# Expert phase: bias rows loaded once and spread across partitions on GpSimd, second-block gathers made conditional, and the Pool queue's list loads and waits rearranged

A Trainium2 kernel in raw Bass, reviewed for correctness before it was run.

## The reference

~~~python
import math
import jax, jax.numpy as jnp
from jax import lax
import numpy as np
D_MODEL = 1024
BATCH = 1
SEQ = 1024
DEPTH = 1
N_MEM = 256
D_MIX = D_MODEL
D_RNN = D_MIX // 2
RNN_HEADS = 8
RNN_HEAD_DIM = D_RNN // RNN_HEADS
CONV_WIDTH = 4
LRU_C = 8.0
D_POOL = D_MIX // 4
POOL_WINDOWS = (2, 4, 8, 16)
POOL_GROUPS = len(POOL_WINDOWS)
POOL_GROUP_DIM = D_POOL // POOL_GROUPS
MAX_WINDOW = max(POOL_WINDOWS)
D_XATTN = D_MIX // 4
XATTN_HEADS = 4
XATTN_HEAD_DIM = D_XATTN // XATTN_HEADS
D_IN = 2 * D_RNN + D_POOL + D_XATTN
N_EXPERTS = 32
TOP_K = 4
D_FF = D_MODEL
SWIGLU_ALPHA = 1.702
SWIGLU_LIMIT = 7.0
MOE_BLOCK = 128
RMS_EPS = 1e-6
kernel_name = "hymba_rglru_pool_memxattn_moe"
def rmsnorm(x, g):
    xf = x.astype(jnp.float32)
    y = xf * lax.rsqrt(jnp.mean(xf * xf, axis=-1, keepdims=True) + RMS_EPS)
    return (y * g.astype(jnp.float32)).astype(x.dtype)
def causal_depthwise_conv(u, w, b):
    y = lax.conv_general_dilated(
        u, w[:, None, :].astype(u.dtype), window_strides=(1,),
        padding=[(CONV_WIDTH - 1, 0)],
        dimension_numbers=("NWC", "WIO", "NWC"),
        feature_group_count=u.shape[-1])
    return y + b.astype(u.dtype)
def rg_lru(u, w_a, b_a, w_i, b_i, lam):
    B, S, C = u.shape
    uh = u.reshape(B, S, RNN_HEADS, RNN_HEAD_DIM)
    r = jax.nn.sigmoid(jnp.einsum("bshi,hij->bshj", uh, w_a).reshape(B, S, C) + b_a)
    i = jax.nn.sigmoid(jnp.einsum("bshi,hij->bshj", uh, w_i).reshape(B, S, C) + b_i)
    log_a = -LRU_C * r.astype(jnp.float32) * jax.nn.softplus(-lam.astype(jnp.float32))
    a = jnp.exp(log_a)
    mult = jnp.sqrt(jnp.maximum(-jnp.expm1(2.0 * log_a), 0.0))
    is_start = (jnp.arange(S) == 0)[None, :, None]
    mult = jnp.where(is_start, 1.0, mult)
    bx = mult * (i * u).astype(jnp.float32)
    def combine(left, right):
        a1, b1 = left
        a2, b2 = right
        return a1 * a2, a2 * b1 + b2
    _, h = lax.associative_scan(combine, (a, bx), axis=1)
    return h.astype(u.dtype)
def multiscale_pool(u, w_pool, scale):
    B, S, _ = u.shape
    uf = u.astype(jnp.float32).reshape(B, S, POOL_GROUPS, POOL_GROUP_DIM)
    csum = jnp.cumsum(uf, axis=1)
    cpad = jnp.pad(csum, ((0, 0), (MAX_WINDOW, 0), (0, 0), (0, 0)))
    pos = jnp.arange(1, S + 1, dtype=jnp.float32)[None, :, None]
    outs = []
    for g, w in enumerate(POOL_WINDOWS):
        prev = cpad[:, MAX_WINDOW - w: MAX_WINDOW - w + S, g]
        mean = (csum[:, :, g] - prev) / jnp.minimum(pos, float(w))
        outs.append(mean - uf[:, :, g])
    d = jnp.stack(outs, axis=2).astype(u.dtype)
    y = jnp.einsum("bsgi,gij->bsgj", d, w_pool).reshape(B, S, D_POOL)
    return y * scale
def memory_cross_attention(q, mem_n, w_mem_kv):
    B, S, _ = q.shape
    kv = mem_n @ w_mem_kv
    k, v = jnp.split(kv, 2, axis=-1)
    qh = q.reshape(B, S, XATTN_HEADS, XATTN_HEAD_DIM)
    kh = k.reshape(B, -1, XATTN_HEADS, XATTN_HEAD_DIM)
    vh = v.reshape(B, -1, XATTN_HEADS, XATTN_HEAD_DIM)
    s = jnp.einsum("bshd,bmhd->bhsm", qh, kh).astype(jnp.float32) * (XATTN_HEAD_DIM ** -0.5)
    p = jax.nn.softmax(s, axis=-1).astype(vh.dtype)
    o = jnp.einsum("bhsm,bmhd->bshd", p, vh)
    return o.reshape(B, S, D_XATTN)
def moe_ffn(x, w_router, b_router, w_gu, b_gu, w_down, b_down):
    B, S, D = x.shape
    T = B * S
    TK = T * TOP_K
    xt = x.reshape(T, D)
    logits = (xt @ w_router + b_router).astype(jnp.float32)
    top_vals, top_idx = lax.top_k(logits, TOP_K)
    gates = jax.nn.softmax(top_vals, axis=-1)
    flat_e = top_idx.reshape(-1).astype(jnp.int32)
    flat_tok = jnp.arange(TK, dtype=jnp.int32) // TOP_K
    order = jnp.argsort(flat_e, stable=True)
    sorted_e = flat_e[order]
    sorted_tok = flat_tok[order]
    sorted_gate = gates.reshape(-1)[order]
    counts = jnp.bincount(flat_e, length=N_EXPERTS)
    padded = ((counts + MOE_BLOCK - 1) // MOE_BLOCK) * MOE_BLOCK
    pad_end = jnp.cumsum(padded)
    pad_start = pad_end - padded
    start = jnp.cumsum(counts) - counts
    dest = pad_start[sorted_e] + (jnp.arange(TK, dtype=jnp.int32) - start[sorted_e])
    n_blocks = (TK + N_EXPERTS * (MOE_BLOCK - 1) + MOE_BLOCK - 1) // MOE_BLOCK
    n_pad = n_blocks * MOE_BLOCK
    buf_tok = jnp.full((n_pad,), T, jnp.int32).at[dest].set(sorted_tok)
    buf_gate = jnp.zeros((n_pad,), jnp.float32).at[dest].set(sorted_gate)
    block_start = jnp.arange(n_blocks, dtype=jnp.int32) * MOE_BLOCK
    block_e = jnp.minimum(jnp.searchsorted(pad_end, block_start, side="right"), N_EXPERTS - 1)
    xpad = jnp.concatenate([xt, jnp.zeros((1, D), xt.dtype)], axis=0)
    def expert_block(args):
        e, tok = args
        xb = xpad[tok]
        gu = xb @ w_gu[e] + b_gu[e]
        g, up = jnp.split(gu, 2, axis=-1)
        g = jnp.minimum(g, SWIGLU_LIMIT)
        up = jnp.clip(up, -SWIGLU_LIMIT, SWIGLU_LIMIT)
        glu = g * jax.nn.sigmoid(g * SWIGLU_ALPHA)
        return ((up + 1.0) * glu) @ w_down[e] + b_down[e]
    yb = lax.map(expert_block, (block_e, buf_tok.reshape(n_blocks, MOE_BLOCK)))
    y = yb.reshape(n_pad, D) * buf_gate[:, None].astype(yb.dtype)
    out = jnp.zeros((T + 1, D), yb.dtype).at[buf_tok].add(y)[:T]
    return out.reshape(B, S, D)
def setup_inputs(seed: int = 0) -> dict:
    key = jax.random.key(seed)
    ks = jax.random.split(key, 24)
    f32 = jnp.float32
    L = DEPTH
    def nrm(k, shape, scale):
        return jax.random.normal(k, shape, f32) * scale
    a_c = jax.random.uniform(ks[9], (L, D_RNN), f32, 0.9, 0.999)
    a0 = a_c ** (1.0 / LRU_C)
    lru_lambda = jnp.log(a0) - jnp.log1p(-a0)
    return {
        "x": nrm(ks[0], (BATCH, SEQ, D_MODEL), 1.0),
        "mem": nrm(ks[1], (BATCH, N_MEM, D_MODEL), 1.0),
        "norm_mix_g": 1.0 + nrm(ks[2], (L, D_MODEL), 0.02),
        "w_in": nrm(ks[3], (L, D_MODEL, D_IN), D_MODEL ** -0.5),
        "conv_w": nrm(ks[4], (L, CONV_WIDTH, D_RNN), CONV_WIDTH ** -0.5),
        "conv_b": nrm(ks[5], (L, D_RNN), 0.01),
        "w_rg_a": nrm(ks[6], (L, RNN_HEADS, RNN_HEAD_DIM, RNN_HEAD_DIM), RNN_HEAD_DIM ** -0.5),
        "b_rg_a": nrm(ks[7], (L, D_RNN), 0.01),
        "w_rg_i": nrm(ks[8], (L, RNN_HEADS, RNN_HEAD_DIM, RNN_HEAD_DIM), RNN_HEAD_DIM ** -0.5),
        "b_rg_i": nrm(ks[10], (L, D_RNN), 0.01),
        "lru_lambda": lru_lambda,
        "w_pool": nrm(ks[11], (L, POOL_GROUPS, POOL_GROUP_DIM, POOL_GROUP_DIM), POOL_GROUP_DIM ** -0.5),
        "pool_scale": 1.0 + nrm(ks[12], (L, D_POOL), 0.1),
        "mem_norm_g": 1.0 + nrm(ks[13], (L, D_MODEL), 0.02),
        "w_mem_kv": nrm(ks[14], (L, D_MODEL, 2 * D_XATTN), D_MODEL ** -0.5),
        "w_out": nrm(ks[15], (L, D_MIX, D_MODEL), D_MIX ** -0.5),
        "norm_ffn_g": 1.0 + nrm(ks[16], (L, D_MODEL), 0.02),
        "w_router": nrm(ks[17], (L, D_MODEL, N_EXPERTS), D_MODEL ** -0.5),
        "b_router": nrm(ks[18], (L, N_EXPERTS), 0.01),
        "w_gu": nrm(ks[19], (L, N_EXPERTS, D_MODEL, 2 * D_FF), D_MODEL ** -0.5),
        "b_gu": nrm(ks[20], (L, N_EXPERTS, 2 * D_FF), 0.01),
        "w_down": nrm(ks[21], (L, N_EXPERTS, D_FF, D_MODEL), D_FF ** -0.5),
        "b_down": nrm(ks[22], (L, N_EXPERTS, D_MODEL), 0.01),
        "final_norm_g": 1.0 + nrm(ks[23], (D_MODEL,), 0.02),
    }
def reference(x, mem, norm_mix_g, w_in, conv_w, conv_b, w_rg_a, b_rg_a, w_rg_i, b_rg_i,
              lru_lambda, w_pool, pool_scale, mem_norm_g, w_mem_kv, w_out, norm_ffn_g,
              w_router, b_router, w_gu, b_gu, w_down, b_down, final_norm_g):
    for l in range(DEPTH):
        h = rmsnorm(x, norm_mix_g[l])
        proj = h @ w_in[l]
        u_rnn = proj[..., :D_RNN]
        g_rnn = proj[..., D_RNN:2 * D_RNN]
        u_pool = proj[..., 2 * D_RNN:2 * D_RNN + D_POOL]
        q_mem = proj[..., 2 * D_RNN + D_POOL:]
        y_rnn = rg_lru(causal_depthwise_conv(u_rnn, conv_w[l], conv_b[l]),
                       w_rg_a[l], b_rg_a[l], w_rg_i[l], b_rg_i[l], lru_lambda[l])
        y_rnn = y_rnn * jax.nn.gelu(g_rnn)
        y_pool = multiscale_pool(u_pool, w_pool[l], pool_scale[l])
        y_mem = memory_cross_attention(q_mem, rmsnorm(mem, mem_norm_g[l]), w_mem_kv[l])
        mixed = jnp.concatenate([y_rnn, y_pool, y_mem], axis=-1)
        x = x + mixed @ w_out[l]
        x = x + moe_ffn(rmsnorm(x, norm_ffn_g[l]), w_router[l], b_router[l],
                        w_gu[l], b_gu[l], w_down[l], b_down[l])
    return rmsnorm(x, final_norm_g)
_drawn_inputs = setup_inputs
def setup_inputs(seed=0):
    import zlib
    import numpy as np
    out = dict(_drawn_inputs(seed))
    spreads = {}
    factors = {'b_rg_a': 52.001,
     'b_rg_i': 31.595,
     'mem_norm_g': 4.605,
     'b_gu': 8.0,
     'b_down': 8.0,
     'final_norm_g': 8.448,
     'b_router': 2.97}
    for name, (base, spread) in spreads.items():
        noise = np.random.default_rng([zlib.crc32(name.encode()), seed]).standard_normal(out[name].shape)
        drawn = base * np.exp(spread * noise) if base else spread * noise
        out[name] = __import__('jax').numpy.asarray(drawn.astype(out[name].dtype))
    for name, factor in factors.items():
        out[name] = (out[name] * factor).astype(out[name].dtype)
    return out
~~~

## The kernel before

This version passed the check below.

Parts that the change does not touch are left out, as marked.

~~~python
import concourse.bass as bass
import numpy as np
from concourse import mybir
from contextlib import ExitStack
F32 = mybir.dt.float32
F32R = mybir.dt.float32r
I32 = mybir.dt.int32
U32 = mybir.dt.uint32
ALU = mybir.AluOpType
ACT = mybir.ActivationFunctionType
AX = mybir.AxisListType
P = 128
SEQ, D = 1024, 1024
TT, KT = SEQ // P, D // P
HALF = 512
N_MEM = 256
MT = N_MEM // P
D_RNN, D_POOL, D_XATTN = 512, 256, 256
D_IN = 2 * D_RNN + D_POOL + D_XATTN
RT, PT_ = D_RNN // P, D_POOL // P
CONV = 4
POOL_WINDOWS = (2, 4, 8, 16)
PAD = max(POOL_WINDOWS)
HEADS, HD = 4, 64
E, TOPK = 32, 4
FF = D
EPS = 1e-6
LRU_C = 8.0
SWIGLU_ALPHA, SWIGLU_LIMIT = 1.702, 7.0
UNIT = 256
CAP = SEQ
UNITS_PER_E = CAP // UNIT
DUMP = P
ROWS = SEQ + DUMP
GU_CH, DN_CH = 4, 2
CH = GU_CH + DN_CH
HALFK = KT // 2
RAW = 4
SPLIT = 6
AHEAD = SPLIT // 2
V_CONVW, V_CONVB, V_BA, V_BI, V_LAM, V_PS, V_GMIX, V_GMEM, V_N = 0, 16, 20, 24, 28, 32, 34, 42, 50
def hold(eng, sem, value, held):
    eng.wait_ge(sem, value)
    eng.sem_inc(held, 1)
def ring_value(item, slots):
    return 16 * (item // slots + 1)
def mixer_phase(nc, dram, scratch, shared):
    ctx = ExitStack()
    with ctx:
        def sb(name, shape, dt=F32):
            return ctx.enter_context(nc.sbuf_tensor(name, shape, dt))
        def sem(name):
            return ctx.enter_context(nc.semaphore(name))
# ... lines 54 to 135 left out
        NORMED = TT + MT
        NPROJ = D_IN // P
        PROJ = [c for r in range(RT) for c in (r, RT + r)] + list(range(2 * RT, NPROJ))
        block = ctx.enter_context(nc.Block("mixer"))
        @block.sync
        def _(sp):
# ... lines 142 to 156 left out
            for item in range(3, NORMED):
                sp.wait_ge(xT_ready, item - 2)
                load_rows(item)
                if item == 4:
# ... lines 161 to 164 left out
            for n in range(3, NPROJ):
                sp.wait_ge(proj_ready, 2 * (n - 2))
                load_w_in(n)
                if n == 3:
                    for item in range(NORMED, NORMED + 3):
                        sp.wait_ge(xT_ready, item - 2)
                        load_rows(item)
                if n >= 4 and n < 4 + RAW:
# ... lines 173 to 175 left out
            sp.wait_ge(rnn_done, RT)
            sp.dma_start(g2_row, dram["norm_ffn_g"][0:1, :].broadcast_to([P, D])).then_inc(gain_in, 16)
            for t in range(TT):
                sp.wait_ge(h2_done, t + 1)
                sp.dma_start(scratch["acc"][t * P:(t + 1) * P, :], x2[t % 2]).then_inc(stored[t % 2], 16)
                sp.dma_start(scratch["h2"][t * P:(t + 1) * P, :], h2[t % 2]).then_inc(stored[t % 2], 16)
                if t + 3 < TT:
                    sp.wait_ge(x2_done, t + 1)
# ... lines 184 to 189 left out
        def _(pool):
# ... lines 191 to 223 left out
            for first, n, w in maps:
                pairs = w.rearrange("(c two) i j -> two i c j", two=2)
                pool.dma_start(blockdiag[0:HD, first:first + n, 0:HD], pairs[0]).then_inc(bd_in, 16)
                pool.dma_start(blockdiag[HD:P, first:first + n, HD:P], pairs[1]).then_inc(bd_in, 16)
            pool.memset(r_pad, 0.0).then_inc(zero_set, 1)
            pool.memset(i_pad[:, 0:PAD], 0.0).then_inc(pads_zero, 1)
# ... lines 230 to 233 left out
            pool.wait_ge(zero_set, 3)
            pool.dma_start(scratch["acc"][SEQ:ROWS, :], r_pad[:, 0:D]).then_inc(zero_out, 16)
            pool.dma_start(scratch["h2"][SEQ:ROWS, :], r_pad[:, 0:D]).then_inc(zero_out, 16)
            pool.dma_start(scratch["table"].rearrange("(p s) w -> p s w", p=P), empty[:, :, :]).then_inc(table_set, 16)
            pool.dma_start(w_r_sb[:, :, :], dram["w_router"][0].rearrange("(k p) n -> p k n", p=P)).then_inc(router_in, 16)
            pool.dma_start(b_r_row[:, :], dram["b_router"][0:1, :].broadcast_to([P, E])).then_inc(router_in, 16)
            pool.wait_ge(table_set, 16)
            for t in range(TT):
                pool.wait_ge(slot_done, t + 1)
                for j in range(TOPK):
                    pool.indirect_dma_start(
                        out=scratch["table"], out_offset=bass.IndirectOffsetOnAxis(ap=sloti[:, t, j:j + 1], axis=0),
                        in_=entry[:, t, j, :], in_offset=None).then_inc(scattered, 16)
        @block.scalar
        def _(act):
# ... lines 249 to 347 left out
            for t in range(TT):
                act.wait_ge(x2_done, t + 1)
                if t >= 2:
                    act.wait_ge(stored[t % 2], 32 * (t // 2))
                nc.scalar.activation(h2[t % 2], x2[t % 2], ACT.Square, accum_out=ss2[:, t % 2:t % 2 + 1]).then_inc(ss2_done, 1)
                act.wait_ge(ms2_done, t + 1)
                nc.scalar.activation(sd2[:, t % 2:t % 2 + 1], ms2[:, t % 2:t % 2 + 1], ACT.Sqrt).then_inc(sd2_done, 1)
# ... lines 355 to 362 left out
        def _(dve):
# ... lines 364 to 368 left out
            V = nc.vector
# ... lines 370 to 372 left out
            def row_scale(s):
                dve.wait_ge(sd_done, s + 1)
                link(V.reciprocal(rs[:, s:s + 1], sd[:, s:s + 1]))
                V.tensor_scalar(rows[:, s % 3, :], rows[:, s % 3, :], rs[:, s:s + 1], None, ALU.mult).then_inc(xn_done, 1)
            def mean_square(s):
                dve.wait_ge(ss_done, s + 1)
                V.tensor_scalar(ms[:, s:s + 1], ss[:, s:s + 1], 1.0 / D, EPS, ALU.mult, ALU.add).then_inc(ms_done, 1)
            def xT_evac(s):
                dve.wait_ge(xT_ready, s + 1)
                gain = V_GMIX if s < TT else V_GMEM
                for b in range(2):
# ... lines 384 to 410 left out
            link(V.scalar_tensor_tensor(t_, y, 0.0, p_, ALU.max, ALU.add))
            V.tensor_scalar(lam[:, 7, :], t_, -LRU_C / 2, None, ALU.mult).then_inc(lam_done, 1)
            dve.wait_ge(consts, 8)
            for j in range(PT_):
# ... lines 415 to 448 left out
            for j in range(PT_):
                dve.wait_ge(pu_done, 2 * j + 2)
                W = PAD + SEQ
# ... lines 452 to 471 left out
            def soft_max(t):
# ... lines 473 to 475 left out
                link(V.tensor_reduce(mx[:, 0, :], bank(4 + 2 * (t % 2), 2).rearrange("p b (h m) -> p (b h) m", h=2),
                                     AX.X, ALU.max))
                V.tensor_scalar(mx[:, 1, :], mx[:, 0, :], -(HD ** -0.5), None, ALU.mult).then_inc(nmax_done, 1)
                dve.wait_ge(exp_done, HEADS * (t + 1))
                link(V.reciprocal(mx[:, 3, :], mx[:, 2, :]))
# ... lines 481 to 499 left out
            def norm(t):
# ... lines 501 to 505 left out
                if t >= 2:
                    dve.wait_ge(h2T_ready, t - 1)
                V.scalar_tensor_tensor(h2[i], x2[i], rs2[:, i:i + 1], g2_row, ALU.mult, ALU.mult).then_inc(h2_done, 1)
            def pick(t):
                dve.wait_ge(logits_ready, t + 1)
                link(V.tensor_tensor(logits[:, :], bank(6)[:, 0, 0:E], b_r_row[:, :], ALU.add))
                link(V.max(top8[:, :], logits[:, :]))
                V.tensor_scalar(small[:, 48:49], top8[:, 0:1], -1.0, None, ALU.mult).then_inc(top_done, 1)
                link(V.max_index(idx8[:, :], top8[:, :], logits[:, :]))
                link(V.tensor_copy(idxf[:, :], idx8[:, 0:TOPK]))
# ... lines 516 to 559 left out
            link(V.tensor_scalar(ucol[:, 8:9], left, float(P), None, ALU.is_gt))
            link(V.tensor_scalar(ucol[:, 6:7], expert, float(E - 1), None, ALU.min))
            link(V.scalar_tensor_tensor(row0, expert, float(UNITS_PER_E), b_, ALU.mult, ALU.add))
            link(V.tensor_scalar(ucol[:, 7:8], row0, float(E * UNITS_PER_E - 1), None, ALU.min))
            link(V.tensor_scalar(ucol[:, 7:8], ucol[:, 7:8], float(UNIT), None, ALU.mult))
            V.tensor_copy(ucol[:, 9:10], end[:, E - 1:E]).then_inc(ucol_done, 1)
            dve.wait_ge(utab_ready, 1)
            link(V.tensor_copy(utab[0:1, :], bank(6)[0:1, 0, :]))
        @block.tensor
        def _(pe):
            T = nc.tensor
# ... lines 571 to 573 left out
            for s in range(NORMED):
# ... lines 575 to 577 left out
                for k in range(KT):
                    last = T.transpose(bank(4 + 2 * (s % 2) + k // 4)[:, 0, (k % 4) * P:(k % 4 + 1) * P],
                                       rows[:, s % 3, k * P:(k + 1) * P], ident[:, :])
                last.then_inc(xT_ready, 1)
            def project(n):
                pe.wait_ge(w_in_in[n % 3], ring_value(n, 3))
# ... lines 584 to 689 left out
            def route(t):
# ... lines 691 to 695 left out
                for k in range(KT):
                    last = T.transpose(bank(4 + k // 4)[:, 0, (k % 4) * P:(k % 4 + 1) * P],
                                       h2[t % 2][:, k * P:(k + 1) * P], ident[:, :])
                last.then_inc(h2T_ready, 1)
                pe.wait_ge(h2T_done, 2 * (t + 1))
# ... lines 701 to 726 left out
            last.then_inc(utab_ready, 1)
def load_half(sp, dram, shared, expert, j):
    at = bass.ds(expert, 1) if not isinstance(expert, int) else slice(expert, expert + 1)
    c, h = j // 2, j % 2
    ks = slice(h * HALFK, (h + 1) * HALFK)
    slot, signal = shared["raw"][:, j % RAW, :, :], shared["raw_in"][j % RAW]
    if c < GU_CH:
        w = dram["w_gu"][0, at].rearrange("a (k p) n -> p (a k) n", p=P)
        q = FF // GU_CH
        for g in range(2):
            lo = g * FF + c * q
            sp.dma_start(slot[:, :, g * q:(g + 1) * q], w[:, ks, lo:lo + q]).then_inc(signal, 16)
    else:
# ... lines 740 to 744 left out
def expert_phase(nc, dram, scratch, shared):
    ctx = ExitStack()
    with ctx:
        def sb(name, shape, dt=F32):
            return ctx.enter_context(nc.sbuf_tensor(name, shape, dt))
        def sem(name):
            return ctx.enter_context(nc.semaphore(name))
        raw, utab, ps, raw_in = shared["raw"], shared["utab"], shared["ps"], shared["raw_in"]
        w_hi = sb("w_hi", [P, SPLIT, HALFK, HALF], F32R)
        w_lo = sb("w_lo", [P, SPLIT, HALFK, HALF], F32R)
        x_rows = sb("x_rows", [P, 2, D])
        xT_hi = sb("xT_hi", [P, KT, UNIT], F32R)
        xT_lo = sb("xT_lo", [P, KT, UNIT], F32R)
        hT_hi = sb("hT_hi", [P, KT, UNIT], F32R)
        hT_lo = sb("hT_lo", [P, KT, UNIT], F32R)
        y = sb("y", [P, 2, D])
        b_gu_row = sb("b_gu_row", [P, 2, FF])
        b_dn_row = sb("b_dn_row", [P, D])
        gu = sb("gu", [P, 2, 2, HALF])
        sg = sb("sg", [P, 2, 2, HALF // 2])
        next_list = sb("next_list", [P, 2, 2], I32)
        this_list = sb("this_list", [P, 2, 2], I32)
        stand_in = sb("stand_in", [1, 2], I32)
        ident = sb("ident2", [P, P])
        hi_done, lo_done, mm_done, acc_free = (sem(n) for n in ("hi_done", "lo_done", "mm_done", "acc_free"))
        gmin_done, sig_done, h_done, pool_step = (sem(n) for n in ("gmin_done", "sig_done2", "h_done", "pool_step2"))
        hT_ready, hT_hi_done, hT_lo_done = (sem(n) for n in ("hT_ready", "hT_hi_done", "hT_lo_done"))
        xT_ready, xT_hi_done, xT_lo_done = (sem(n) for n in ("xT_ready2", "xT_hi_done", "xT_lo_done"))
        y_biased, y_gated = sem("y_biased"), sem("y_gated")
        b_gu_in, b_dn_in, next_in, this_in, x_in, added = (
            sem(n) for n in ("b_gu_in", "b_dn_in", "next_in", "this_in", "x_in", "added"))
        id_done = sem("id_done")
        held = {e: sem(f"held_{e}") for e in ("sp", "pool", "act", "dve", "pe")}
        Q = FF // GU_CH
        block = ctx.enter_context(nc.Block("experts"))
        def unit_value(eng, row, u, top):
            return eng.value_load(utab[0:1, bass.ds(u + row * P, 1)], min_val=0, max_val=top)
        def n_units(eng):
            return eng.value_load(utab[0:1, 3 * P:3 * P + 1], min_val=1, max_val=E + TOPK * SEQ // UNIT)
        @block.sync
        def _(sp):
            n = n_units(sp)
            with sp.Fori(0, n) as u:
                expert = unit_value(sp, 0, u, E - 1)
                after = unit_value(sp, 0, u + 1, E - 1)
                for j in range(RAW, RAW + 2 * CH):
                    hold(sp, lo_done, 2 * CH * u + j - RAW + 1, held["sp"])
                    if j < 2 * CH:
                        load_half(sp, dram, shared, expert, j)
                    else:
                        with sp.If(u + 1 < n):
                            load_half(sp, dram, shared, after, j - 2 * CH)
        @block.gpsimd
        def _(pool):
            G = nc.gpsimd
            n = n_units(pool)
            pool.memset(ident[:, :], 0.0).then_inc(pool_step, 1)
            pool.wait_ge(pool_step, 1)
            pool.affine_select(out=ident[:, :], in_=ident[:, :], compare_op=ALU.not_equal, fill=1.0,
                               base=0, pattern=[[-1, P]], channel_multiplier=1).then_inc(id_done, 1)
            def load_list(dst, row0, signal):
                pool.dma_start(dst[:, :, :], scratch["table"][bass.ds(row0, UNIT), :]
                               .rearrange("(b p) w -> p b w", p=P)).then_inc(signal, 16)
            def gate_up_bias(expert):
                pool.dma_start(b_gu_row[:, :, :].rearrange("p g f -> p (g f)"),
                               dram["b_gu"][0, bass.ds(expert, 1)].broadcast_to([P, 2 * FF])).then_inc(b_gu_in, 16)
            def gather():
                for b in range(2):
                    pool.indirect_dma_start(
                        out=x_rows[:, b, :], out_offset=None, in_=scratch["h2"],
                        in_offset=bass.IndirectOffsetOnAxis(ap=next_list[:, b, 0:1], axis=0)).then_inc(x_in, 16)
            for i in range(2):
                pool.dma_start(stand_in[:, :], scratch["table"][0:1, :]).then_inc(added, 16)
                pool.wait_ge(added, 16 * (i + 1))
            load_list(next_list, unit_value(pool, 1, 0, E * CAP - UNIT), next_in)
            pool.wait_ge(next_in, 16)
            gather()
            gate_up_bias(unit_value(pool, 0, 0, E - 1))
            with pool.Fori(0, n) as u:
                expert = unit_value(pool, 0, u, E - 1)
                expert_next = unit_value(pool, 0, u + 1, E - 1)
                row0 = unit_value(pool, 1, u, E * CAP - UNIT)
                row0_next = unit_value(pool, 1, u + 1, E * CAP - UNIT)
                two = unit_value(pool, 2, u, 1)
                hold(pool, added, 32 * u + 32, held["pool"])
                load_list(this_list, row0, this_in)
                hold(pool, x_in, 32 * (u + 1), held["pool"])
                load_list(next_list, row0_next, next_in)
                pool.dma_start(b_dn_row[:, :], dram["b_down"][0, bass.ds(expert, 1)].broadcast_to([P, D]))\
                    .then_inc(b_dn_in, 16)
                for c in range(GU_CH):
                    par = c % 2
                    hold(pool, sig_done, 2 * (GU_CH * u + c + 1), held["pool"])
                    def swiglu(nb, c=c, par=par):
                        gate, up = gu[:, par, 0:nb, 0:Q], gu[:, par, 0:nb, Q:2 * Q]
                        G.tensor_tensor(gate, gate, sg[:, par, 0:nb, :], ALU.mult).then_inc(pool_step, 1)
                        pool.wait_ge(pool_step, GU_CH * u + c + 2)
                        G.tensor_tensor(up, up, gate, ALU.mult).then_inc(h_done, 1)
                    with pool.If(two > 0):
                        swiglu(2)
                    with pool.Else():
                        swiglu(1)
                    if c == 0:
                        hold(pool, next_in, 16 * (u + 2), held["pool"])
                        hold(pool, xT_ready, KT // 2 * (u + 1), held["pool"])
                        gather()
                gate_up_bias(expert_next)
                hold(pool, y_gated, DN_CH * (u + 1), held["pool"])
                with pool.If(two > 0):
                    pool.indirect_dma_start(
                        out=scratch["acc"], out_offset=bass.IndirectOffsetOnAxis(ap=this_list[:, 1, 0:1], axis=0),
                        in_=y[:, 1, :], in_offset=None, compute_op=ALU.add).then_inc(added, 16)
                with pool.Else():
                    pool.dma_start(stand_in[:, :], scratch["table"][0:1, :]).then_inc(added, 16)
                pool.indirect_dma_start(
                    out=scratch["acc"], out_offset=bass.IndirectOffsetOnAxis(ap=this_list[:, 0, 0:1], axis=0),
                    in_=y[:, 0, :], in_offset=None, compute_op=ALU.add).then_inc(added, 16)
            hold(pool, added, 32 * n + 32, held["pool"])
            hold(pool, x_in, 32 * (n + 1), held["pool"])
            hold(pool, next_in, 16 * (n + 1), held["pool"])
            hold(pool, b_gu_in, 16 * (n + 1), held["pool"])
        @block.scalar
        def _(act):
            n = n_units(act)
            def split_hi(j):
                nc.scalar.activation(w_hi[:, j % SPLIT, :, :], raw[:, j % RAW, :, :], ACT.Copy).then_inc(hi_done, 1)
            def x_hi(nb):
                def emit(g):
                    nc.scalar.activation(xT_hi[:, 2 * g:2 * g + 2, 0:nb * P],
                                         ps[:, 6 + g % 2, :].rearrange("p (k t) -> p k t", k=2)[:, :, 0:nb * P],
                                         ACT.Copy).then_inc(xT_hi_done, 1)
                return emit
            def next_x(base, two):
                with act.If(two > 0):
                    for g in range(KT // 2):
                        act.wait_ge(xT_ready, base + g + 1)
                        x_hi(2)(g)
                with act.Else():
                    for g in range(KT // 2):
                        act.wait_ge(xT_ready, base + g + 1)
                        x_hi(1)(g)
            act.preload_act_table(ACT.Sigmoid)
            next_x(0, unit_value(act, 2, 0, 1))
            for j in range(SPLIT):
                act.wait_ge(raw_in[j % RAW], 32 * (j // RAW + 1))
                split_hi(j)
            with act.Fori(0, n) as u:
                two = unit_value(act, 2, u, 1)
                two_next = unit_value(act, 2, u + 1, 1)
                def sigmoid(c):
                    hold(act, gmin_done, 2 * (GU_CH * u + c) + 1, held["act"])
                    def for_nb(nb):
                        up = gu[:, c % 2, 0:nb, Q:2 * Q]
# ... lines 898 to 900 left out
                        nc.scalar.activation(up, up, ACT.Copy, bias=1.0).then_inc(sig_done, 1)
                    with act.If(two > 0):
                        for_nb(2)
                    with act.Else():
                        for_nb(1)
                def h_hi(c):
                    hold(act, hT_ready, GU_CH * u + c + 1, held["act"])
                    for_nb = lambda nb: nc.scalar.activation(
                        hT_hi[:, 2 * c:2 * c + 2, 0:nb * P],
                        ps[:, 4 + c % 2, :].rearrange("p (k t) -> p k t", k=2)[:, :, 0:nb * P],
                        ACT.Copy).then_inc(hT_hi_done, 1)
                    with act.If(two > 0):
                        for_nb(2)
                    with act.Else():
                        for_nb(1)
                def gate_y(c):
                    i = c - GU_CH
                    hold(act, y_biased, DN_CH * u + i + 1, held["act"])
                    cols = slice(i * HALF, (i + 1) * HALF)
                    gates = this_list[:, :, 1].bitcast(F32)
                    hold(act, this_in, 16 * (u + 1), held["act"])
                    with act.If(two > 0):
                        nc.scalar.activation(y[:, 1, cols], y[:, 1, cols], ACT.Copy, scale=gates[:, 1:2])
                        nc.scalar.activation(y[:, 0, cols], y[:, 0, cols], ACT.Copy, scale=gates[:, 0:1]).then_inc(y_gated, 1)
                    with act.Else():
                        nc.scalar.activation(y[:, 0, cols], y[:, 0, cols], ACT.Copy, scale=gates[:, 0:1]).then_inc(y_gated, 1)
                def splits(c, hs):
# ... lines 928 to 931 left out
                for c in range(CH):
                    hold(act, mm_done, CH * u + c + 1, held["act"])
                    if c < AHEAD:
                        splits(c, (0,))
# ... lines 936 to 939 left out
                    else:
                        if c < GU_CH:
                            sigmoid(c)
                            h_hi(c - 1)
                        with act.If(u + 1 < n):
                            splits(c, (0, 1))
                        if c == GU_CH - 1:
                            next_x(KT // 2 * (u + 1), two_next)
                            h_hi(c)
                        if c >= GU_CH:
                            gate_y(c)
        @block.vector
        def _(dve):
            V = nc.vector
            n = n_units(dve)
            dve.sem_inc(acc_free, 1)
            dve.sem_inc(hT_lo_done, 1)
            def split_lo(j, before):
                dve.wait_ge(hi_done, before + j + 1)
                V.tensor_tensor(w_lo[:, j % SPLIT, :, :], raw[:, j % RAW, :, :], w_hi[:, j % SPLIT, :, :].bitcast(F32),
                                ALU.subtract).then_inc(lo_done, 1)
            def next_x(base, two):
                def emit(g, nb):
                    dve.wait_ge(xT_hi_done, base + g + 1)
                    V.tensor_tensor(xT_lo[:, 2 * g:2 * g + 2, 0:nb * P],
                                    ps[:, 6 + g % 2, :].rearrange("p (k t) -> p k t", k=2)[:, :, 0:nb * P],
                                    xT_hi[:, 2 * g:2 * g + 2, 0:nb * P].bitcast(F32), ALU.subtract).then_inc(xT_lo_done, 1)
                with dve.If(two > 0):
                    for g in range(KT // 2):
                        emit(g, 2)
                with dve.Else():
                    for g in range(KT // 2):
                        emit(g, 1)
            next_x(0, unit_value(dve, 2, 0, 1))
            for j in range(SPLIT):
                split_lo(j, 0)
            with dve.Fori(0, n) as u:
                two = unit_value(dve, 2, u, 1)
                two_next = unit_value(dve, 2, u + 1, 1)
                def evacuate(c):
                    hold(dve, mm_done, CH * u + c + 1, held["dve"])
                    if c < GU_CH:
                        if c == 0:
                            hold(dve, b_gu_in, 16 * (u + 1), held["dve"])
                        if c >= 2:
                            hold(dve, hT_ready, GU_CH * u + c - 1, held["dve"])
                        bias = b_gu_row[:, :, c * Q:(c + 1) * Q]
                        dst = lambda nb: gu[:, c % 2, 0:nb, :]
                    else:
                        if c == GU_CH:
                            hold(dve, b_dn_in, 16 * (u + 1), held["dve"])
                            hold(dve, added, 32 * u + 32, held["dve"])
                        i = c - GU_CH
                        bias = b_dn_row[:, i * HALF:(i + 1) * HALF].rearrange("p (g q) -> p g q", g=2)
                        dst = lambda nb: y[:, 0:nb, i * HALF:(i + 1) * HALF]
                    def emit(nb):
                        ins = V.tensor_tensor(dst(nb).rearrange("p b (g q) -> p b g q", g=2),
                                              ps[:, 2 * (c % 2):2 * (c % 2) + nb, :].rearrange("p b (g q) -> p b g q", g=2),
                                              bias.unsqueeze(1).broadcast_to([P, nb, 2, HALF // 2]), ALU.add)
                        ins.then_inc(acc_free, 1)
                        if c >= GU_CH:
                            V.engine_nop().then_inc(y_biased, 1)
                        if c < GU_CH:
                            gate, up = gu[:, c % 2, 0:nb, 0:Q], gu[:, c % 2, 0:nb, Q:2 * Q]
                            dve.wait_ge(acc_free, CH * u + c + 2)
                            V.tensor_scalar(gate, gate, SWIGLU_LIMIT, None, ALU.min).then_inc(gmin_done, 1)
                            V.tensor_scalar(up, up, -SWIGLU_LIMIT, SWIGLU_LIMIT, ALU.max, ALU.min).then_inc(gmin_done, 1)
                    with dve.If(two > 0):
                        emit(2)
                    with dve.Else():
                        emit(1)
                def h_lo(c):
                    hold(dve, hT_hi_done, GU_CH * u + c + 1, held["dve"])
                    for_nb = lambda nb: V.tensor_tensor(
                        hT_lo[:, 2 * c:2 * c + 2, 0:nb * P],
                        ps[:, 4 + c % 2, :].rearrange("p (k t) -> p k t", k=2)[:, :, 0:nb * P],
                        hT_hi[:, 2 * c:2 * c + 2, 0:nb * P].bitcast(F32), ALU.subtract).then_inc(hT_lo_done, 1)
                    with dve.If(two > 0):
                        for_nb(2)
                    with dve.Else():
                        for_nb(1)
                for c in range(CH):
# ... lines 1022 to 1028 left out
                    else:
                        if c < GU_CH:
                            h_lo(c - 1)
                        with dve.If(u + 1 < n):
                            split_lo(j, 2 * CH * u)
                            split_lo(j + 1, 2 * CH * u)
                        if c == GU_CH - 1:
                            next_x(KT // 2 * (u + 1), two_next)
                            h_lo(c)
        @block.tensor
        def _(pe):
            T = nc.tensor
            n = n_units(pe)
            def transpose_x(base, two, after_unit, groups=range(KT // 2)):
                for g in groups:
                    if g >= 2 or after_unit:
                        pe.wait_ge(xT_lo_done, base + g - 1)
                    def block_of(b, g=g):
                        for j in range(2):
                            last = T.transpose(ps[:, 6 + g % 2, (2 * j + b) * P:(2 * j + b + 1) * P],
                                               x_rows[:, b, (2 * g + j) * P:(2 * g + j + 1) * P], ident[:, :])
                        return last
                    with pe.If(two > 0):
                        block_of(1)
                    block_of(0).then_inc(xT_ready, 1)
            pe.wait_ge(id_done, 1)
            pe.wait_ge(x_in, 32)
            transpose_x(0, unit_value(pe, 2, 0, 1), False)
            with pe.Fori(0, n) as u:
                two = unit_value(pe, 2, u, 1)
                two_next = unit_value(pe, 2, u + 1, 1)
                def three_pass(c, b, k, first, last_k):
                    hi, lo = (xT_hi, xT_lo) if c < GU_CH else (hT_hi, hT_lo)
                    rows_b = slice(b * P, (b + 1) * P)
                    out = ps[:, 2 * (c % 2) + b, :]
                    T.matmul(out, hi[:, k, rows_b], w_hi[:, (2 * c + k // HALFK) % SPLIT, k % HALFK, :], start=first, stop=False)
                    T.matmul(out, hi[:, k, rows_b], w_lo[:, (2 * c + k // HALFK) % SPLIT, k % HALFK, :], start=False, stop=False)
                    return T.matmul(out, lo[:, k, rows_b], w_hi[:, (2 * c + k // HALFK) % SPLIT, k % HALFK, :], start=False, stop=last_k)
# ... lines 1067 to 1070 left out
                def chunk(c, ks, base_lo):
                    for h in range(2):
                        half = [k for k in ks if k // HALFK == h]
                        if half:
                            pe.wait_ge(lo_done, base_lo + 2 * c + h + 1)
                    with pe.If(two > 0):
                        part(c, 1, ks)
                    return part(c, 0, ks)
                def transpose_h(c):
                    hold(pe, h_done, GU_CH * u + c + 1, held["pe"])
                    if c >= 2:
                        pe.wait_ge(hT_lo_done, GU_CH * u + c - 1 + 1)
                    else:
                        pe.wait_ge(hT_lo_done, GU_CH * u + 1)
                    def block_of(b):
                        for j in range(2):
                            last = T.transpose(ps[:, 4 + c % 2, (2 * j + b) * P:(2 * j + b + 1) * P],
                                               gu[:, c % 2, b, Q + j * P:Q + (j + 1) * P], ident[:, :])
                        return last
                    with pe.If(two > 0):
                        block_of(1)
                    block_of(0).then_inc(hT_ready, 1)
                base_lo = 2 * CH * u
                pe.wait_ge(xT_lo_done, KT // 2 * (u + 1))
                for c in range(GU_CH):
                    if c < 2:
                        pe.wait_ge(acc_free, CH * u + 1)
                    else:
                        pe.wait_ge(acc_free, CH * u + c - 1 + 1)
                    chunk(c, range(KT), base_lo).then_inc(mm_done, 1)
                    if c:
                        transpose_h(c - 1)
                pe.wait_ge(acc_free, CH * u + GU_CH - 1 + 1)
                pe.wait_ge(hT_lo_done, GU_CH * u + GU_CH - 1 + 1)
                chunk(GU_CH, range(3), base_lo)
                pe.wait_ge(x_in, 32 * (u + 2))
                transpose_x(KT // 2 * (u + 1), two_next, True, (0, 1))
                chunk(GU_CH, range(3, KT - 2), base_lo)
                transpose_x(KT // 2 * (u + 1), two_next, True, (2, 3))
                transpose_h(GU_CH - 1)
                pe.wait_ge(hT_lo_done, GU_CH * (u + 1) + 1)
                chunk(GU_CH, range(KT - 2, KT), base_lo).then_inc(mm_done, 1)
                pe.wait_ge(acc_free, CH * u + GU_CH + 1)
                chunk(GU_CH + 1, range(KT), base_lo).then_inc(mm_done, 1)
def final_phase(nc, dram, scratch, out):
    ctx = ExitStack()
    with ctx:
        def sb(name, shape, dt=F32):
            return ctx.enter_context(nc.sbuf_tensor(name, shape, dt))
        def sem(name):
            return ctx.enter_context(nc.semaphore(name))
        acc = sb("acc_sb", [P, TT, D])
        square = sb("square", [P, D])
        gain = sb("gain", [P, D])
        stat = sb("stat", [P, 4, TT])
        acc_in = [sem(f"acc_in{t}") for t in range(TT)]
        gain_in, ssq, msq, root, inv, normed, out_done = (
            sem(n) for n in ("gain_in", "ssq", "msq", "root", "inv", "normed", "out_done"))
        block = ctx.enter_context(nc.Block("final"))
        @block.sync
        def _(sp):
            for t in range(TT):
                sp.dma_start(acc[:, t, :], scratch["acc"][t * P:(t + 1) * P, :]).then_inc(acc_in[t], 16)
            for t in range(TT):
                sp.wait_ge(normed, t + 1)
# ... lines 1136 to 1138 left out
        def _(act):
            act.dma_start(gain[:, :], dram["final_norm_g"].unsqueeze(0).broadcast_to([P, D])).then_inc(gain_in, 16)
            for t in range(TT):
                act.wait_ge(acc_in[t], 16)
# ... lines 1143 to 1148 left out
        def _(dve):
            V = nc.vector
# ... lines 1151 to 1160 left out
def hymba_moe_kernel(nc, dram, out):
    scratch = {
        "h2": nc.dram_tensor("h2_rows", (ROWS, D), F32, kind="Internal").ap(),
        "acc": nc.dram_tensor("acc_rows", (ROWS, D), F32, kind="Internal").ap(),
        "table": nc.dram_tensor("token_lists", (E * CAP, 2), I32, kind="Internal").ap(),
    }
    with ExitStack() as ctx:
        shared = {
            "raw": ctx.enter_context(nc.sbuf_tensor("raw_weights", [P, RAW, HALFK, HALF], F32)),
            "utab": ctx.enter_context(nc.sbuf_tensor("unit_table", [1, 4 * P], I32)),
            "ps": ctx.enter_context(nc.psum_tensor("ps", [P, 8, HALF], F32)),
            "raw_in": [ctx.enter_context(nc.semaphore(f"raw_in{i}")) for i in range(RAW)],
        }
        mixer_phase(nc, dram, scratch, shared)
        expert_phase(nc, dram, scratch, shared)
        final_phase(nc, dram, scratch, out)
_INS = ["x", "mem", "norm_mix_g", "w_in", "conv_w", "conv_b", "w_rg_a", "b_rg_a", "w_rg_i", "b_rg_i",
        "lru_lambda", "w_pool", "pool_scale", "mem_norm_g", "w_mem_kv", "w_out", "norm_ffn_g",
        "w_router", "b_router", "w_gu", "b_gu", "w_down", "b_down", "final_norm_g"]
def kernel(**inputs):
    import numpy as _np
# ... lines 1182 to 1186 left out
    for name in _INS:
        a = _np.ascontiguousarray(inputs[name])
        arrays[f"in_{name}"] = a
        dram[name] = nc.dram_tensor(f"in_{name}", a.shape, _mybir.dt.from_np(a.dtype), kind="ExternalInput").ap()
    out = nc.dram_tensor("out_rows", (1, SEQ, D), _mybir.dt.float32, kind="ExternalOutput").ap()
# ... lines 1192 to 1195 left out
~~~

## The change

The change cuts DMA traffic on the Pool queue during the expert loop. Each bias row is fetched as a single row into a buffer that is idle at the time (`x_rows` for `b_gu`, `y` for `b_down`) and copied to all partitions by `partition_broadcast`, replacing a 128-way broadcast DMA. The second token block is gathered only when the unit has one, with a small stand-in load keeping the `x_in` count uniform. List loads move behind the first SwiGLU chunk, and TensorE waits for the low halves of `hT` in two steps so the down projection can start earlier.

~~~diff
--- before.py
+++ after.py
@@ -773,8 +773,9 @@
         y_biased, y_gated = sem("y_biased"), sem("y_gated")
         b_gu_in, b_dn_in, next_in, this_in, x_in, added = (
             sem(n) for n in ("b_gu_in", "b_dn_in", "next_in", "this_in", "x_in", "added"))
         id_done = sem("id_done")
+        b_gu_done, b_dn_done = sem("b_gu_done"), sem("b_dn_done")
         held = {e: sem(f"held_{e}") for e in ("sp", "pool", "act", "dve", "pe")}
         Q = FF // GU_CH
         block = ctx.enter_context(nc.Block("experts"))
         def unit_value(eng, row, u, top):
@@ -804,35 +805,39 @@
                                base=0, pattern=[[-1, P]], channel_multiplier=1).then_inc(id_done, 1)
             def load_list(dst, row0, signal):
                 pool.dma_start(dst[:, :, :], scratch["table"][bass.ds(row0, UNIT), :]
                                .rearrange("(b p) w -> p b w", p=P)).then_inc(signal, 16)
+            def gather(two):
+                pool.indirect_dma_start(
+                    out=x_rows[:, 0, :], out_offset=None, in_=scratch["h2"],
+                    in_offset=bass.IndirectOffsetOnAxis(ap=next_list[:, 0, 0:1], axis=0)).then_inc(x_in, 16)
+                with pool.If(two > 0):
+                    pool.indirect_dma_start(
+                        out=x_rows[:, 1, :], out_offset=None, in_=scratch["h2"],
+                        in_offset=bass.IndirectOffsetOnAxis(ap=next_list[:, 1, 0:1], axis=0)).then_inc(x_in, 16)
+                with pool.Else():
+                    pool.dma_start(stand_in[:, :], scratch["table"][0:1, :]).then_inc(x_in, 16)
             def gate_up_bias(expert):
-                pool.dma_start(b_gu_row[:, :, :].rearrange("p g f -> p (g f)"),
-                               dram["b_gu"][0, bass.ds(expert, 1)].broadcast_to([P, 2 * FF])).then_inc(b_gu_in, 16)
-            def gather():
-                for b in range(2):
-                    pool.indirect_dma_start(
-                        out=x_rows[:, b, :], out_offset=None, in_=scratch["h2"],
-                        in_offset=bass.IndirectOffsetOnAxis(ap=next_list[:, b, 0:1], axis=0)).then_inc(x_in, 16)
-            for i in range(2):
-                pool.dma_start(stand_in[:, :], scratch["table"][0:1, :]).then_inc(added, 16)
-                pool.wait_ge(added, 16 * (i + 1))
+                pool.dma_start(x_rows[0:1, :, :].rearrange("p b n -> p (b n)"), dram["b_gu"][0, bass.ds(expert, 1)])\
+                    .then_inc(b_gu_in, 16)
+            def gate_up_bias_spread():
+                G.partition_broadcast(b_gu_row[:, :, :].rearrange("p g f -> p (g f)"),
+                                      x_rows[0:1, :, :].rearrange("p b n -> p (b n)")).then_inc(b_gu_done, 1)
+            first = unit_value(pool, 0, 0, E - 1)
+            gate_up_bias(first)
+            pool.wait_ge(b_gu_in, 16)
+            gate_up_bias_spread()
+            pool.wait_ge(b_gu_done, 1)
             load_list(next_list, unit_value(pool, 1, 0, E * CAP - UNIT), next_in)
             pool.wait_ge(next_in, 16)
-            gather()
-            gate_up_bias(unit_value(pool, 0, 0, E - 1))
+            gather(unit_value(pool, 2, 0, 1))
             with pool.Fori(0, n) as u:
                 expert = unit_value(pool, 0, u, E - 1)
                 expert_next = unit_value(pool, 0, u + 1, E - 1)
                 row0 = unit_value(pool, 1, u, E * CAP - UNIT)
                 row0_next = unit_value(pool, 1, u + 1, E * CAP - UNIT)
                 two = unit_value(pool, 2, u, 1)
-                hold(pool, added, 32 * u + 32, held["pool"])
-                load_list(this_list, row0, this_in)
-                hold(pool, x_in, 32 * (u + 1), held["pool"])
-                load_list(next_list, row0_next, next_in)
-                pool.dma_start(b_dn_row[:, :], dram["b_down"][0, bass.ds(expert, 1)].broadcast_to([P, D]))\
-                    .then_inc(b_dn_in, 16)
+                two_next = unit_value(pool, 2, u + 1, 1)
                 for c in range(GU_CH):
                     par = c % 2
                     hold(pool, sig_done, 2 * (GU_CH * u + c + 1), held["pool"])
                     def swiglu(nb, c=c, par=par):
@@ -844,12 +849,23 @@
                         swiglu(2)
                     with pool.Else():
                         swiglu(1)
                     if c == 0:
+                        hold(pool, x_in, 32 * (u + 1), held["pool"])
+                        load_list(next_list, row0_next, next_in)
+                        hold(pool, added, 32 * u + 32, held["pool"])
+                        load_list(this_list, row0, this_in)
+                        pool.dma_start(y[0:1, 0, :], dram["b_down"][0, bass.ds(expert, 1)]).then_inc(b_dn_in, 16)
+                    if c == 1:
                         hold(pool, next_in, 16 * (u + 2), held["pool"])
                         hold(pool, xT_ready, KT // 2 * (u + 1), held["pool"])
-                        gather()
+                        gather(two_next)
+                        hold(pool, b_dn_in, 16 * (u + 1), held["pool"])
+                        G.partition_broadcast(b_dn_row[:, :], y[0:1, 0, :]).then_inc(b_dn_done, 1)
+                hold(pool, xT_ready, KT // 2 * (u + 2), held["pool"])
                 gate_up_bias(expert_next)
+                hold(pool, b_gu_in, 16 * (u + 2), held["pool"])
+                gate_up_bias_spread()
                 hold(pool, y_gated, DN_CH * (u + 1), held["pool"])
                 with pool.If(two > 0):
                     pool.indirect_dma_start(
                         out=scratch["acc"], out_offset=bass.IndirectOffsetOnAxis(ap=this_list[:, 1, 0:1], axis=0),
@@ -861,9 +877,8 @@
                     in_=y[:, 0, :], in_offset=None, compute_op=ALU.add).then_inc(added, 16)
             hold(pool, added, 32 * n + 32, held["pool"])
             hold(pool, x_in, 32 * (n + 1), held["pool"])
             hold(pool, next_in, 16 * (n + 1), held["pool"])
-            hold(pool, b_gu_in, 16 * (n + 1), held["pool"])
         @block.scalar
         def _(act):
             n = n_units(act)
             def split_hi(j):
@@ -979,16 +994,16 @@
                 def evacuate(c):
                     hold(dve, mm_done, CH * u + c + 1, held["dve"])
                     if c < GU_CH:
                         if c == 0:
-                            hold(dve, b_gu_in, 16 * (u + 1), held["dve"])
+                            hold(dve, b_gu_done, u + 1, held["dve"])
                         if c >= 2:
                             hold(dve, hT_ready, GU_CH * u + c - 1, held["dve"])
                         bias = b_gu_row[:, :, c * Q:(c + 1) * Q]
                         dst = lambda nb: gu[:, c % 2, 0:nb, :]
                     else:
                         if c == GU_CH:
-                            hold(dve, b_dn_in, 16 * (u + 1), held["dve"])
+                            hold(dve, b_dn_done, u + 1, held["dve"])
                             hold(dve, added, 32 * u + 32, held["dve"])
                         i = c - GU_CH
                         bias = b_dn_row[:, i * HALF:(i + 1) * HALF].rearrange("p (g q) -> p g q", g=2)
                         dst = lambda nb: y[:, 0:nb, i * HALF:(i + 1) * HALF]
@@ -1100,12 +1115,13 @@
                     chunk(c, range(KT), base_lo).then_inc(mm_done, 1)
                     if c:
                         transpose_h(c - 1)
                 pe.wait_ge(acc_free, CH * u + GU_CH - 1 + 1)
-                pe.wait_ge(hT_lo_done, GU_CH * u + GU_CH - 1 + 1)
+                pe.wait_ge(hT_lo_done, GU_CH * u + 2 + 1)
                 chunk(GU_CH, range(3), base_lo)
                 pe.wait_ge(x_in, 32 * (u + 2))
                 transpose_x(KT // 2 * (u + 1), two_next, True, (0, 1))
+                pe.wait_ge(hT_lo_done, GU_CH * u + 3 + 1)
                 chunk(GU_CH, range(3, KT - 2), base_lo)
                 transpose_x(KT // 2 * (u + 1), two_next, True, (2, 3))
                 transpose_h(GU_CH - 1)
                 pe.wait_ge(hT_lo_done, GU_CH * (u + 1) + 1)
~~~

## The check

The check is the build for the chip, then a run in the instruction-level simulator with its race detector on. The run must end, and the outputs must be finite and agree with the reference within bounds. The ways it can end:

A. it passes
B. a data race: two accesses to the same memory (SBUF, PSUM or DRAM) that nothing orders, a PSUM bank conflict among them
C. a semaphore race: a wait that different increments can meet, or an increment or clear that is not ordered with a wait and can change what the wait sees
D. deadlock or hang: instructions wait on each other for ever, whether the build finds the cycle, the simulator stops, or the run times out
E. NaN or inf turns up in an output or on the way
F. wrong values: finite, but they differ from the reference by more than the check allows
G. a read of memory that was never written or still holds another tile's data, or an access out of bounds
H. the build refuses the kernel: no space, an operand or instruction that the hardware rules do not allow, or a check of the builder such as low-precision accumulation
I. the chip stops the program with an error

## The review, before the run

**`added` (least trusted).** The old Pool preamble ran `for i in range(2): pool.dma_start(stand_in[:, :], ...).then_inc(added, 16)`, which brought the semaphore to 32 before the loop. The diff deletes that loop, wait included, and nothing replaces it. The new stand-in in `gather` increments `x_in`, not `added`.

The waits still expect the offset:
- Pool at `c == 0`: `hold(pool, added, 32 * u + 32, ...)`.
- DVE at `c == GU_CH`: `hold(dve, added, 32 * u + 32, ...)`.
- After the loop: `hold(pool, added, 32 * n + 32, ...)`.

The remaining increments are the two at the end of each trip, 16 + 16 whichever branch `two` takes. On reaching the wait in trip u, `added` is 32u and the target is 32u + 32. In trip 0 that is 0 against 32. The increments that could raise it come later on the same Pool queue, behind the wait. The final hold would also fall short, at 32n against 32n + 32.

The omitted lines in this phase lie in the scalar, vector and tensor blocks. The old totals balanced exactly with the 32 from the preamble, so no hidden increment exists.

Trip 0 engine by engine:
- Pool finishes `swiglu` for c = 0, so `h_done` is 1. It passes `x_in` at 32, issues the next list and stops at `added`.
- TensorE passes `transpose_h(0)` and stops in `transpose_h(1)` at `h_done >= 2`.
- ScalarE and DVE then wait on TensorE, and SP waits on `lo_done`. No engine can release another.

**Does another fault come first?**
- `x_rows` in the preamble: the bias DMA is followed by `pool.wait_ge(b_gu_in, 16)`, the broadcast, `pool.wait_ge(b_gu_done, 1)`, and only then `gather`. Ordered.
- `b_gu_row`: DVE reads it after `hold(dve, b_gu_done, u + 1, ...)`. Ordered.
- `x_rows[:, 1, :]` for a single-block unit: TensorE transposes block 1 only under `two > 0`, so no unwritten data is read.
- `next_list` reload: behind `x_in` at 32(u+1), which covers both DMAs of the gather. Safe.
- Build: the row DMAs match in shape ([1, 2048] and [1, 1024]). `partition_broadcast` works SBUF to SBUF, with no PSUM operand on GpSimd. The Pool block carries a few more register values, a small risk.

**Later code, if the semaphore were primed.**
- `b_gu_row` overwrite: the spread follows the c = 3 `sig_done` hold, which follows DVE's last bias read. Safe.
- `gate_up_bias(expert_next)` over `x_rows`: behind `hold(pool, xT_ready, KT // 2 * (u + 2), ...)`, when all four groups have been transposed. Safe.
- The next gather over `x_rows`: behind c = 0's `sig_done`, which depends on `b_gu_done` through DVE. Safe.
- `y[0:1, 0, :]` as staging: written after the `added` hold, and DVE overwrites `y` only after `b_dn_done`. Safe.
- `b_dn_row` overwrite: the previous trip's `y_gated` hold follows DVE's reads. Safe.
- `hT_lo_done` is seeded with 1, so 4u + 3 means `h_lo(1)` and covers k = 0 to 3 for `range(3)`. 4u + 4 means `h_lo(2)` and covers k = 4 and 5 for `range(3, KT - 2)`. Both are right, and DVE issues `h_lo(2)` before `next_x`, so this split adds no cycle.
- `b_gu_in` reaches 16(u+2) and `next_in` 16(u+2) at their waits. Balanced.
- Numerics: bias values and matmul passes are unchanged.

The Trainium skill's page on debugging hangs lists an unsatisfiable set of semaphore waits as a cause of a kernel hang, and the `added` wait is one.

Chances: A 2%, B 2%, C 1%, D 91%, E 0.5%, F 0.5%, G 1%, H 1.5%, I 0.5%.
Forecast: D

## The result

The version deadlocked.

~~~text
DeadlockException: Deadlock detected!
simulate(): machine quiescent with 5 timeline(s) still parked — deadlock:
  core 0 I-2544: parked on SemWait { wait: SyncWait { sync_type: semaphore, id: 183, ant_name: Some("lo_done"), wait_mode: sem_ge_reg, wait_value: None, wait_reg: Some("SP_tmp_2540") }, receive_overhead_ns: 0 }
  core 0 I-2758: parked on SemWait { wait: SyncWait { sync_type: semaphore, id: 203, ant_name: Some("added"), wait_mode: sem_ge_reg, wait_value: None, wait_reg: Some("Pool_tmp_2755") }, receive_overhead_ns: 8 }
  core 0 I-3091: parked on SemWait { wait: SyncWait { sync_type: semaphore, id: 190, ant_name: Some("hT_ready"), wait_mode: sem_ge_reg, wait_value: None, wait_reg: Some("Activation_tmp_3068") }, receive_overhead_ns: 4 }
  core 0 I-3450: parked on SemWait { wait: SyncWait { sync_type: semaphore, id: 191, ant_name: Some("hT_hi_done"), wait_mode: sem_ge_reg, wait_value: None, wait_reg: Some("DVE_tmp_3447") }, receive_overhead_ns: 11 }
  core 0 I-3912: parked on SemWait { wait: SyncWait { sync_type: semaphore, id: 188, ant_name: Some("h_done"), wait_mode: sem_ge_reg, wait_value: None, wait_reg: Some("PE_tmp_3909") }, receive_overhead_ns: 12 }
  Core 0: PL waits for an instruction of its own.
  The program has branches, so an instruction said to be still to come may never run.
  Core 0: PL is stuck at I-2758 (EventSemaphore, just before kernel.py:807): added (Sem203) is 0 and must be >= 32. PL I-2873 (DMACopy, kernel.py:870) would add 16, but comes 66 instructions after this wait, on the same engine; 2 more instructions would add to it.
  Core 0: PE is stuck at I-3912 (EventSemaphore, just before kernel.py:1102): h_done (Sem188) is 1 and must be >= 2. PL I-2736 (TensorTensor, kernel.py:847) adds 1 on each pass of its loop, and PL is stuck in that loop at I-2758; 7 more instructions would add to it.
  Core 0: ACT is stuck at I-3091 (EventSemaphore, just before kernel.py:923): hT_ready (Sem190) is 1 and must be >= 2. PE I-3847 (Matmult, kernel.py:1102) adds 1 on each pass of its loop, and PE is stuck in that loop at I-3912; 3 more instructions would add to it.
  Core 0: SP is stuck at I-2544 (EventSemaphore, just before kernel.py:738): lo_done (Sem183) is 11 and must be >= 12. DVE I-3376 (TensorTensor, kernel.py:974) adds 1 on each pass of its loop, and DVE is stuck in that loop at I-3450; 11 more instructions would add to it.
[cut]
~~~

## The repair

A later version passed the same check. Against the failing version:

~~~diff
--- before.py
+++ after.py
@@ -816,18 +816,21 @@
                         in_offset=bass.IndirectOffsetOnAxis(ap=next_list[:, 1, 0:1], axis=0)).then_inc(x_in, 16)
                 with pool.Else():
                     pool.dma_start(stand_in[:, :], scratch["table"][0:1, :]).then_inc(x_in, 16)
             def gate_up_bias(expert):
                 pool.dma_start(x_rows[0:1, :, :].rearrange("p b n -> p (b n)"), dram["b_gu"][0, bass.ds(expert, 1)])\
                     .then_inc(b_gu_in, 16)
             def gate_up_bias_spread():
                 G.partition_broadcast(b_gu_row[:, :, :].rearrange("p g f -> p (g f)"),
                                       x_rows[0:1, :, :].rearrange("p b n -> p (b n)")).then_inc(b_gu_done, 1)
+            for i in range(2):
+                pool.dma_start(stand_in[:, :], scratch["table"][0:1, :]).then_inc(added, 16)
+                pool.wait_ge(added, 16 * (i + 1))
             first = unit_value(pool, 0, 0, E - 1)
             gate_up_bias(first)
             pool.wait_ge(b_gu_in, 16)
             gate_up_bias_spread()
             pool.wait_ge(b_gu_done, 1)
             load_list(next_list, unit_value(pool, 1, 0, E * CAP - UNIT), next_in)
             pool.wait_ge(next_in, 16)
             gather(unit_value(pool, 2, 0, 1))
             with pool.Fori(0, n) as u:
~~~

## Why

**The fault.** The change deletes two increments of `added` and leaves the waits that counted on them. The earlier version had, in the Pool preamble:

`for i in range(2):`
`pool.dma_start(stand_in[:, :], scratch["table"][0:1, :]).then_inc(added, 16)`
`pool.wait_ge(added, 16 * (i + 1))`

That left `added` at 32 before the loop. In the rewritten preamble no line increments it. The new stand-in load inside `gather` is almost the same line, but it ends in `.then_inc(x_in, 16)`.

**The arithmetic.** In each trip, two DMAs at the end of the Pool body add 16 each: block 1's accumulate or its stand-in, then block 0's accumulate. On entry to trip u, `added` is therefore at most 32u, while `hold(pool, added, 32 * u + 32, held["pool"])` asks for 32u + 32. In trip 0 that is 0 against 32, the pair the tool prints: "added (Sem203) is 0 and must be >= 32".

**The waiter and the holder.** In code order the wait stands in the `if c == 0:` part, and every increment of `added` stands after it in the same Pool stream. The tool says so: an adding instruction "comes 66 instructions after this wait, on the same engine", and only 2 more exist. Pool waits for itself.

**The other four engines follow from Pool.**
- Pool has run `swiglu` for c = 0, so `h_done` is 1. The one for c = 1 comes after the wait.
- TensorE stops in `transpose_h(1)` of trip 0, which needs GU_CH * 0 + 1 + 1 = 2: "h_done (Sem188) is 1 and must be >= 2".
- ScalarE stops in `h_hi(1)` with `hT_ready` at 1, needing 2 from TensorE.
- DVE is parked on `hT_hi_done`, which ScalarE raises. Its values are not in the part of the message that is shown.
- SP is parked on `lo_done`, 11 against 12, which DVE raises.

**The repair.** It puts the two-iteration loop back ahead of `first = unit_value(pool, 0, 0, E - 1)` and changes nothing else. With 32 in hand, `added` stands at 32u + 32 once the DMAs of the trips before u have landed, so Pool's wait at `c == 0` and DVE's wait at `c == GU_CH` can be met. After n trips it is 32n + 32, which the final hold asks for.

This is a cure rather than a silencing. The waits stay. Pool's at `c == 0` still holds back the reload of `this_list` and the staging in `y`, and DVE's still holds back its writes to `y`, until the previous trip's accumulating DMAs have finished.

**Lines that have nothing to do with it.** The row loads of the biases, `partition_broadcast`, the conditional gather, the moved list loads and the split `hT_lo_done` wait are the same in the version that passed. Moving the `added` hold from the top of the loop body to c = 0 is not the cause either: at the top it would meet the same 0 against 32 (not run).

**Not settled.** Taking the 32 out of all three waits instead should balance the counts as well (not run). Nothing shown tests whether the inner `pool.wait_ge(added, 16 * (i + 1))` of the restored loop is needed.

## On a chip

A chip would very likely hang too: the Trainium skill's page "Debugging Trainium Hangs" names an unsatisfiable set of semaphore waits as a cause of kernel hangs, and by the code the only increments of `added` lie behind the wait on Pool's own queue. No run on a chip is shown.

## The review in hindsight

The review found the fault and forecast D. The deciding step was to set the waits' constant against what remained: "In trip 0 that is 0 against 32", with the missing 32 traced to the deleted preamble loop and the stand-in in `gather` seen to increment `x_in` instead.

It also predicted the state of the run: `h_done` at 1, TensorE in `transpose_h(1)`, SP on `lo_done`. Its argument that hidden lines could not supply the increment rested on the earlier totals having balanced exactly, and the tool's count of three adding instructions agrees.

One detail is loose. "ScalarE and DVE then wait on TensorE" holds directly only for ScalarE, which is parked on `hT_ready`. DVE is parked on `hT_hi_done`, which ScalarE raises in `h_hi`, so DVE waits on TensorE only through ScalarE.

Its account of the rest of the change as sound fits the result, since the repaired version keeps all of it and passes.

## What to carry to other kernels

When a change rewrites the code ahead of a loop, recount every semaphore whose waits carry a constant offset, such as `32 * u + 32`: something that can run without passing the wait must supply that offset. Where the trip itself does not, a line before the loop must, and it may be a dummy load that looks useless. Check which semaphore each similar-looking line increments, because a stand-in that survives under another semaphore does not replace the one removed. For a wait on trip 0, list all increments, on any engine, that can run before it is passed. If the semaphore is still below the wait's value and the only increments left come later on the same engine, that engine cannot proceed.
